# Earlier issue of the adaptive-modulation products for the first two heads of each attention tile on the tensor engine

A Trainium2 kernel in raw Bass, reviewed for correctness before it was run.

## The reference

~~~python
import math
import jax
import jax.numpy as jnp
from jax import lax
import numpy as np
D_MODEL = 1024
BATCH = 1
SEQ = 1024
DEPTH = 2
GRID_W = 64
CTX_LEN = 256
ROPE_BASE = 10000.0
A_HEADS = 4
A_DQK = D_MODEL // (8 * A_HEADS)
A_DV = 2 * A_DQK
A_WIDTH = A_HEADS * A_DV
A_QK = A_HEADS * 2 * A_DQK
Q_BLOCK = 128
B_HEADS = 4
B_DK = D_MODEL // (4 * B_HEADS)
B_DV = D_MODEL // (4 * B_HEADS)
B_WIDTH = B_HEADS * B_DV
B_QK = B_HEADS * B_DK
RET_CHUNK = 128
RET_LOG_GAMMA = tuple(math.log(1.0 - 2.0 ** (-5 - h)) for h in range(B_HEADS))
C_GROUPS = 4
C_WIDTH = D_MODEL // 4
C_GW = C_WIDTH // C_GROUPS
POOL_WINDOWS = (2, 4, 8, 16)
D_WIDTH = D_MODEL // 4
CONV_K = 31
MIX_WIDTH = A_WIDTH + B_WIDTH + C_WIDTH + D_WIDTH
D_FF = ((8 * D_MODEL + 3 * 256 - 1) // (3 * 256)) * 256
COL_SIZES = (A_QK, A_WIDTH, B_QK, B_WIDTH, A_QK, B_QK, B_WIDTH, B_WIDTH, C_WIDTH, 2 * D_WIDTH)
CTX_COLS = A_QK + A_WIDTH + B_QK + B_WIDTH
IN_COLS = sum(COL_SIZES)
kernel_name = 'hybrid_diffusion_parallel_groups'
def _rms_norm(x, g, eps=1e-6):
    xf = x.astype(jnp.float32)
    y = xf * lax.rsqrt(jnp.mean(xf * xf, axis=-1, keepdims=True) + eps)
    return (y * g.astype(jnp.float32)).astype(x.dtype)
def _layer_norm(x, g, b, eps=1e-5):
    xf = x.astype(jnp.float32)
    mu = jnp.mean(xf, axis=-1, keepdims=True)
    var = jnp.mean(jnp.square(xf - mu), axis=-1, keepdims=True)
    y = (xf - mu) * lax.rsqrt(var + eps) * g.astype(jnp.float32) + b.astype(jnp.float32)
    return y.astype(x.dtype)
def _modulate(h, shift, scale):
    return h * (1 + scale) + shift
def _split_cols(u):
    parts, start = [], 0
    for size in COL_SIZES:
        if start >= u.shape[-1]:
            break
        parts.append(u[..., start:start + size])
        start += size
    return parts
def _axial_rope(row, col, d, dtype):
    n_freq = d // 4
    inv = ROPE_BASE ** (-jnp.arange(n_freq, dtype=jnp.float32) / n_freq)
    ang = jnp.concatenate([row.astype(jnp.float32)[:, None] * inv,
                           col.astype(jnp.float32)[:, None] * inv], axis=-1)
    return jnp.cos(ang).astype(dtype), jnp.sin(ang).astype(dtype)
def _apply_rope(x, cos, sin):
    x1, x2 = jnp.split(x, 2, axis=-1)
    return jnp.concatenate([x1 * cos - x2 * sin, x1 * sin + x2 * cos], axis=-1)
def _heads_qk(u):
    b, t, _ = u.shape
    return u.reshape(b, t, A_HEADS, 2, A_DQK).transpose(0, 2, 3, 1, 4)
def _heads_v(u, n_heads):
    b, t, w = u.shape
    return u.reshape(b, t, n_heads, w // n_heads).transpose(0, 2, 1, 3)
def _diff_attend(q, k, v, lam):
    s = jnp.einsum('bhcqd,bhckd->bhcqk', q, k, preferred_element_type=jnp.float32) * (A_DQK ** -0.5)
    p = jax.nn.softmax(s, axis=-1)
    w = p[:, :, 0] - lam * p[:, :, 1]
    return jnp.einsum('bhqk,bhkd->bhqd', w.astype(v.dtype), v)
def _diff_attn_blocks(q, k_all, v_all, lam):
    b, h, _, t, d = q.shape
    nb = t // Q_BLOCK
    qb = q.reshape(b, h, 2, nb, Q_BLOCK, d).transpose(3, 0, 1, 2, 4, 5)
    out = lax.map(lambda qi: _diff_attend(qi, k_all, v_all, lam), qb)
    return out.transpose(1, 2, 0, 3, 4).reshape(b, h, t, A_DV)
def _diff_head_out(o, g, lam_init):
    b, h, t, dv = o.shape
    o = _rms_norm(o.transpose(0, 2, 1, 3), g, eps=1e-5) * (1.0 - lam_init)
    return o.reshape(b, t, h * dv)
def _chunk(x):
    b, h, t, d = x.shape
    return x.reshape(b, h, t // RET_CHUNK, RET_CHUNK, d)
def _ret_scan(kc, vc, s0):
    c = kc.shape[3]
    lg = jnp.asarray(RET_LOG_GAMMA, jnp.float32)
    j = jnp.arange(c, dtype=jnp.float32)
    w_end = jnp.exp(lg[:, None] * (c - 1.0 - j))
    kv = jnp.einsum('bhncd,hc,bhnce->nbhde', kc.astype(jnp.float32), w_end,
                    vc.astype(jnp.float32))
    chunk_decay = jnp.exp(lg * c)[None, :, None, None]
    def step(s, kv_n):
        return chunk_decay * s + kv_n, s
    s_fin, s_prev = lax.scan(step, s0, kv)
    return s_prev, s_fin
def _ret_out(qc, kc, vc, s_prev):
    c = qc.shape[3]
    lg = jnp.asarray(RET_LOG_GAMMA, jnp.float32)
    j = jnp.arange(c, dtype=jnp.float32)
    dist = j[:, None] - j[None, :]
    dmat = jnp.where(dist >= 0, jnp.exp(lg[:, None, None] * jnp.maximum(dist, 0.0)), 0.0)
    qf, kf, vf = qc.astype(jnp.float32), kc.astype(jnp.float32), vc.astype(jnp.float32)
    scores = jnp.einsum('bhncd,bhnmd->bhncm', qf, kf) * dmat[None, :, None]
    y = jnp.einsum('bhncm,bhnme->bhnce', scores, vf)
    cross_decay = jnp.exp(lg[:, None] * (j + 1.0))
    y = y + jnp.einsum('bhncd,nbhde->bhnce', qf, s_prev) * cross_decay[None, :, None, :, None]
    b, h, n, _, dv = y.shape
    return y.reshape(b, h, n * c, dv)
def _retention(q, k, v, s0):
    qc, kc, vc = _chunk(q), _chunk(k), _chunk(v)
    s_prev, s_fin = _ret_scan(kc, vc, s0)
    return _ret_out(qc, kc, vc, s_prev), s_fin
def _head_layer_norm(y, dtype, eps=1e-6):
    b, h, t, d = y.shape
    mu = jnp.mean(y, axis=-1, keepdims=True)
    var = jnp.mean(jnp.square(y - mu), axis=-1, keepdims=True)
    yn = (y - mu) * lax.rsqrt(var + eps)
    return yn.transpose(0, 2, 1, 3).reshape(b, t, h * d).astype(dtype)
def _pool_mixer(u, w_pool_l, s_pool_l):
    b, t, cw = u.shape
    uf = u.astype(jnp.float32)
    csum = jnp.concatenate([jnp.zeros((b, 1, cw), jnp.float32), jnp.cumsum(uf, axis=1)], axis=1)
    pos = jnp.arange(t)
    parts = []
    for g, w in enumerate(POOL_WINDOWS):
        lo = jnp.clip(pos - w // 2, 0, t)
        hi = jnp.clip(pos + w - w // 2, 0, t)
        cs = csum[..., g * C_GW:(g + 1) * C_GW]
        mean = (cs[:, hi] - cs[:, lo]) / (hi - lo).astype(jnp.float32)[None, :, None]
        parts.append(mean - uf[..., g * C_GW:(g + 1) * C_GW])
    d = jnp.stack(parts, axis=2)
    y = jnp.einsum('btgc,gce->btge', d, w_pool_l.astype(jnp.float32)).reshape(b, t, cw)
    return (y * s_pool_l.astype(jnp.float32)).astype(u.dtype)
def _conformer_conv(u, conv_w_l, conv_b_l, ln_g_l, ln_b_l, w_pw2_l):
    a, g = jnp.split(u, 2, axis=-1)
    h = a * jax.nn.sigmoid(g)
    h = lax.conv_general_dilated(h, conv_w_l, window_strides=(1,),
                                 padding=[(CONV_K // 2, CONV_K // 2)],
                                 dimension_numbers=('NWC', 'WIO', 'NWC'),
                                 feature_group_count=D_WIDTH) + conv_b_l
    h = _layer_norm(h, ln_g_l, ln_b_l)
    return jax.nn.silu(h) @ w_pw2_l
def _swiglu(h, wg, wu, wd):
    return (jax.nn.silu(h @ wg) * (h @ wu)) @ wd
def _mixing(u_lat, u_ctx, w_in_l, w_out_l, lam, lam_init, g_subln_l, w_pool_l, s_pool_l,
            conv_w_l, conv_b_l, conv_ln_g_l, conv_ln_b_l, w_conv_out_l, rope_a, rope_b, last):
    dtype = u_lat.dtype
    bsz = u_lat.shape[0]
    p_lat = u_lat @ w_in_l
    p_ctx = u_ctx @ (w_in_l[:, :CTX_COLS] if last else w_in_l)
    kA_l, vA_l, kB_l, vB_l, qA_l, qB_l, gF_l, gB_l, pool_l, glu_l = _split_cols(p_lat)
    pc = _split_cols(p_ctx)
    qA = _apply_rope(_heads_qk(qA_l), *rope_a)
    kA_ctx = _heads_qk(pc[0])
    vA_ctx = _heads_v(pc[1], A_HEADS)
    kA_all = jnp.concatenate([kA_ctx, _apply_rope(_heads_qk(kA_l), *rope_a)], axis=3)
    vA_all = jnp.concatenate([vA_ctx, _heads_v(vA_l, A_HEADS)], axis=2)
    yA_lat = _diff_head_out(_diff_attn_blocks(qA, kA_all, vA_all, lam), g_subln_l, lam_init)
    k_scale = B_DK ** -0.5
    qB = _apply_rope(_heads_v(qB_l, B_HEADS), *rope_b)
    kB = _apply_rope(_heads_v(kB_l, B_HEADS), *rope_b) * k_scale
    vB = _heads_v(vB_l, B_HEADS)
    kB_ctx = _heads_v(pc[2], B_HEADS) * k_scale
    vB_ctx = _heads_v(pc[3], B_HEADS)
    s0 = jnp.zeros((bsz, B_HEADS, B_DK, B_DV), jnp.float32)
    flip = lambda t: jnp.flip(t, axis=2)
    if last:
        s_cf = _ret_scan(_chunk(kB_ctx), _chunk(vB_ctx), s0)[1]
        s_cb = _ret_scan(_chunk(flip(kB_ctx)), _chunk(flip(vB_ctx)), s0)[1]
    else:
        qB_ctx = _heads_v(pc[5], B_HEADS)
        yf_c, s_cf = _retention(qB_ctx, kB_ctx, vB_ctx, s0)
        yb_c, s_cb = _retention(flip(qB_ctx), flip(kB_ctx), flip(vB_ctx), s0)
        yB_ctx = (jax.nn.silu(pc[6]) * _head_layer_norm(yf_c, dtype)
                  + jax.nn.silu(pc[7]) * _head_layer_norm(flip(yb_c), dtype))
    yf = _retention(qB, kB, vB, s_cf)[0]
    yb = flip(_retention(flip(qB), flip(kB), flip(vB), s_cb)[0])
    yB_lat = jax.nn.silu(gF_l) * _head_layer_norm(yf, dtype) + jax.nn.silu(gB_l) * _head_layer_norm(yb, dtype)
    yC_lat = _pool_mixer(pool_l, w_pool_l, s_pool_l)
    yD_lat = _conformer_conv(glu_l, conv_w_l, conv_b_l, conv_ln_g_l, conv_ln_b_l, w_conv_out_l)
    y_lat = jnp.concatenate([yA_lat, yB_lat, yC_lat, yD_lat], axis=-1) @ w_out_l
    if last:
        return y_lat, None
    yA_ctx = _diff_head_out(_diff_attend(_heads_qk(pc[4]), kA_ctx, vA_ctx, lam), g_subln_l, lam_init)
    yC_ctx = _pool_mixer(pc[8], w_pool_l, s_pool_l)
    yD_ctx = _conformer_conv(pc[9], conv_w_l, conv_b_l, conv_ln_g_l, conv_ln_b_l, w_conv_out_l)
    y_ctx = jnp.concatenate([yA_ctx, yB_ctx, yC_ctx, yD_ctx], axis=-1) @ w_out_l
    return y_lat, y_ctx
def setup_inputs(seed: int = 0) -> dict:
    key = jax.random.key(seed)
    ks = jax.random.split(key, 28)
    L, D = DEPTH, D_MODEL
    def nrm(k, shape, s):
        return jax.random.normal(k, shape, jnp.float32) * s
    def gain(k, shape):
        return 1.0 + 0.1 * jax.random.normal(k, shape, jnp.float32)
    return {
        'x': nrm(ks[0], (BATCH, SEQ, D), 1.0),
        'c': nrm(ks[1], (BATCH, D), 1.0),
        'ctx': nrm(ks[2], (BATCH, CTX_LEN, D), 1.0),
        'c_ctx': nrm(ks[3], (D,), 1.0),
        'w_ada': nrm(ks[4], (L, D, 6 * D), 0.5 * D ** -0.5),
        'b_ada': nrm(ks[5], (L, 6 * D), 0.02),
        'g_pre_mix': gain(ks[6], (L, D)),
        'g_post_mix': gain(ks[7], (L, D)),
        'g_pre_ffn': gain(ks[8], (L, D)),
        'g_post_ffn': gain(ks[9], (L, D)),
        'w_in': nrm(ks[10], (L, D, IN_COLS), D ** -0.5),
        'w_out': nrm(ks[11], (L, MIX_WIDTH, D), MIX_WIDTH ** -0.5),
        'lam_q1': nrm(ks[12], (L, A_DQK), 0.1),
        'lam_k1': nrm(ks[13], (L, A_DQK), 0.1),
        'lam_q2': nrm(ks[14], (L, A_DQK), 0.1),
        'lam_k2': nrm(ks[15], (L, A_DQK), 0.1),
        'g_subln': gain(ks[16], (L, A_DV)),
        'w_pool': nrm(ks[17], (L, C_GROUPS, C_GW, C_GW), C_GW ** -0.5),
        's_pool': 0.5 + 0.1 * jax.random.normal(ks[18], (L, C_WIDTH), jnp.float32),
        'conv_w': nrm(ks[19], (L, CONV_K, 1, D_WIDTH), CONV_K ** -0.5),
        'conv_b': nrm(ks[20], (L, D_WIDTH), 0.02),
        'conv_ln_g': gain(ks[21], (L, D_WIDTH)),
        'conv_ln_b': nrm(ks[22], (L, D_WIDTH), 0.02),
        'w_conv_out': nrm(ks[23], (L, D_WIDTH, D_WIDTH), D_WIDTH ** -0.5),
        'w_ffn_gate': nrm(ks[24], (L, D, D_FF), D ** -0.5),
        'w_ffn_up': nrm(ks[25], (L, D, D_FF), D ** -0.5),
        'w_ffn_down': nrm(ks[26], (L, D_FF, D), D_FF ** -0.5),
    }
def reference(x, c, ctx, c_ctx, w_ada, b_ada, g_pre_mix, g_post_mix, g_pre_ffn, g_post_ffn,
              w_in, w_out, lam_q1, lam_k1, lam_q2, lam_k2, g_subln, w_pool, s_pool,
              conv_w, conv_b, conv_ln_g, conv_ln_b, w_conv_out, w_ffn_gate, w_ffn_up, w_ffn_down):
    t_len = x.shape[1]
    ROWS = t_len // GRID_W
    row = jnp.repeat(jnp.arange(ROWS, dtype=jnp.int32), GRID_W)
    col = jnp.tile(jnp.arange(GRID_W, dtype=jnp.int32), ROWS)
    rope_a = _axial_rope(row, col, A_DQK, x.dtype)
    rope_b = _axial_rope(row, col, B_DK, x.dtype)
    sc = jax.nn.silu(c)
    scc = jax.nn.silu(c_ctx)
    h_lat, h_ctx = x, ctx
    for l in range(DEPTH):
        last = l == DEPTH - 1
        mod_lat = (sc @ w_ada[l] + b_ada[l])[:, None, :]
        mod_ctx = (scc @ w_ada[l] + b_ada[l])[None, None, :]
        sm, cm, gm, sf, cf, gf = jnp.split(mod_lat, 6, axis=-1)
        sm_c, cm_c, gm_c, sf_c, cf_c, gf_c = jnp.split(mod_ctx, 6, axis=-1)
        lam_init = 0.8 - 0.6 * math.exp(-0.3 * l)
        lam = (jnp.exp(jnp.sum(lam_q1[l] * lam_k1[l]).astype(jnp.float32))
               - jnp.exp(jnp.sum(lam_q2[l] * lam_k2[l]).astype(jnp.float32)) + lam_init)
        u_lat = _modulate(_rms_norm(h_lat, g_pre_mix[l]), sm, cm)
        u_ctx = _modulate(_rms_norm(h_ctx, g_pre_mix[l]), sm_c, cm_c)
        y_lat, y_ctx = _mixing(u_lat, u_ctx, w_in[l], w_out[l], lam, lam_init, g_subln[l],
                               w_pool[l], s_pool[l], conv_w[l], conv_b[l], conv_ln_g[l],
                               conv_ln_b[l], w_conv_out[l], rope_a, rope_b, last)
        h_lat = h_lat + gm * _rms_norm(y_lat, g_post_mix[l])
        f_lat = _swiglu(_modulate(_rms_norm(h_lat, g_pre_ffn[l]), sf, cf),
                        w_ffn_gate[l], w_ffn_up[l], w_ffn_down[l])
        h_lat = h_lat + gf * _rms_norm(f_lat, g_post_ffn[l])
        if not last:
            h_ctx = h_ctx + gm_c * _rms_norm(y_ctx, g_post_mix[l])
            f_ctx = _swiglu(_modulate(_rms_norm(h_ctx, g_pre_ffn[l]), sf_c, cf_c),
                            w_ffn_gate[l], w_ffn_up[l], w_ffn_down[l])
            h_ctx = h_ctx + gf_c * _rms_norm(f_ctx, g_post_ffn[l])
    return h_lat
_drawn_inputs = setup_inputs
def setup_inputs(seed=0):
    import zlib
    import numpy as np
    out = dict(_drawn_inputs(seed))
    spreads = {}
    factors = {'lam_q1': 26.857,
     'lam_k1': 5.361,
     'lam_q2': 8.0,
     'lam_k2': 200.0,
     'conv_b': 8.0,
     'conv_ln_g': 2.724,
     'conv_ln_b': 35.899,
     'g_subln': 3.816,
     's_pool': 3.522}
    for name, (base, spread) in spreads.items():
        noise = np.random.default_rng([zlib.crc32(name.encode()), seed]).standard_normal(out[name].shape)
        drawn = base * np.exp(spread * noise) if base else spread * noise
        out[name] = jnp.asarray(drawn.astype(out[name].dtype))
    for name, factor in factors.items():
        out[name] = (out[name] * factor).astype(out[name].dtype)
    return out
~~~

## The kernel before

This version passed the check below.

Parts that the change does not touch are left out, as marked.

~~~python
import math
from contextlib import ExitStack
import numpy as np
import concourse.bass as bass
from concourse import mybir
ALU = mybir.AluOpType
ACT = mybir.ActivationFunctionType
AX = mybir.AxisListType
F32 = mybir.dt.float32
F16 = mybir.dt.float16
P = 128
D = 1024
KD = D // P
LAYERS = 2
CTX, LAT = 256, 1024
TOK = CTX + LAT
NTILE = TOK // P
CT = CTX // P
DFF = 2816
NF = DFF // P
FPARTS = (8, 6, 8)
NIN = 22
HA, DQ, DV = 4, 32, 64
HB, DK = 4, 64
TAPS, HALF = 31, 15
PADW = HALF + CTX + HALF + LAT + HALF
SEG = ((HALF, 0, CTX), (2 * HALF + CTX, CTX, LAT))
WS, XS = 64.0, 16.0
UNS = 1.0 / (WS * XS)
H, U, G, Y = 0, 8, 16, 24
CD_UNITS, B_UNITS, A_UNITS = 6, 10, 6
LAYER_UNITS = NIN + 2 * KD + 4 * FPARTS[0] + KD * (len(FPARTS) + 1)
LAM_INIT = [0.8 - 0.6 * math.exp(-0.3 * l) for l in range(LAYERS)]
LOG_GAMMA = [math.log(1.0 - 2.0 ** (-5 - h)) for h in range(HB)]
SCORE = DQ ** -0.5 / (XS * XS)
SMALLS = {"g_pre": KD * 2, "g_post": KD * 2, "conv_w": 2 * TAPS, "conv_b": 2, "ln_g": 2, "ln_b": 2,
          "s_pool": 2, "g_sub": 1}
SM_AT = {}
# ... lines 39 to 42 left out
SM_W = _at
# ... lines 44 to 57 left out
STEPS = norm_steps()
H_STEPS = [s for s in STEPS if s[0] % 2 == 0]
Y_STEPS = [s for s in STEPS if s[0] % 2]
# ... lines 61 to 89 left out
def build(nc, a, out):
    with ExitStack() as ctx:
        def sb(name, shape, dt=F32):
            return ctx.enter_context(nc.sbuf_tensor(name, shape, dt))
        def sem(name):
            return ctx.enter_context(nc.semaphore(name))
        R = sb("R", [P, 32, TOK])
        X = sb("X", [P, 4 * PADW])
# ... lines 98 to 103 left out
        SW = sb("SW", [P, 768])
        T = sb("T", [P, 1024])
# ... lines 106 to 121 left out
        PS = ctx.enter_context(nc.psum_tensor("PS", [P, 8, 512], F32))
        R16 = R[:, :, :].rearrange("p r t -> p (r t)").bitcast(F16).rearrange("p (r t) -> p r t", r=32)
        PSF = PS[:, :, :].rearrange("p b t -> p (b t)")
# ... lines 125 to 156 left out
        RB = R[:, 18:20, :].rearrange("p r t -> p (r t)")
# ... lines 158 to 164 left out
        KV_BANKS = ((7, 4), (5, 2))
# ... lines 166 to 169 left out
        AO = R[:, U + 7, 0:768].rearrange("p (i h e) -> p i h e", i=3, h=HA)
# ... lines 171 to 179 left out
        PAIRS = KD // 2
        PER_LAYER = dict(
# ... lines 182 to 194 left out
        S = {n: sem(n) for n in
# ... lines 196 to 203 left out
        ring_landed = [sem(f"ring_landed{j}") for j in range(3)]
        S |= {n: sem(n) for n in "scores nbias maxed exps w wt_ps wt pv pv_out".split()}
        X16 = X[:, :].bitcast(F16)
        STACK_BANKS = (6, 7, 0, 3)
        VALUE_BANKS = (1, 4, 2, 5)
# ... lines 209 to 214 left out
        TILE_TURNS = 3
        TAIL = 2
# ... lines 217 to 232 left out
        def a_out_at(l, n, turn):
            end = lambda n, turn: TILE_TURNS * n + (2 * turn - 1)
            before = end(n, 0) if turn else end(n - 1, 1)
            return [c for c, x in sorted(a_done(l).items()) if before < x <= end(n, turn)]
        def a_tile(l, v):
            c = next(c for c, (w, _, _, _, last) in enumerate(a_chunks(l)) if w == v and last)
# ... lines 239 to 271 left out
        UK = gemm_list()
# ... lines 273 to 275 left out
        h_save = nc.dram_tensor("h_save", (KD, P, TOK), F32, kind="Internal").ap()
        R_H16 = R16[:, H:H + KD, :].rearrange("p r t -> p (r t)")
        R_Y = R[:, Y:Y + KD, :].rearrange("p r t -> p (r t)")
# ... lines 279 to 291 left out
        SAVED = ((0,), (1,), (2,), (3,), (4,), (5,), (6,), (7,))
        PRODUCTS = (0, "t2", "t3", "t1", "t4", 2, 3)
        READ = (None, 1, 2, 4, 5, 6, 7)
        S_SUMS = X[:, 3200:3200 + 2048].rearrange("p (s k m) -> p s k m", s=4, k=PAIRS)
        S_OF = {1: 1, 2: 2, 3: 0, 6: 3}
        S_RAW = {0: (0, 0), 4: (1, PAIRS), 5: (0, PAIRS)}
# ... lines 298 to 316 left out
        def s_free(nf, t):
            before = [x for x in range(t) if s_slot(nf, x) == s_slot(nf, t)]
            return before[-1] if before else None
        block = ctx.enter_context(nc.Block())
        def by_head(col0, half):
            return rtab[:, col0 + 4 * half:col0 + 4 * half + 4].rearrange("p (h e) -> p h e", e=1).to_broadcast([P, HB, 64])
        heads = lambda ap: ap.rearrange("p (h e) -> p h e", h=HB)
        B_ORDER = [1, 0] + list(range(NTILE - 1, CT - 1, -1))
# ... lines 325 to 337 left out
        OUT_SLOTS = ({"sum1": 0, "root1": 1, "rows": ((), (), (0, 1, 2, 3), (4, 5, 6, 7), (), (), (), ()),
# ... lines 339 to 341 left out
        END_SLOTS = dict(OUT_SLOTS[0], u=((),) * 6 + ((0, 1, 2), (3, 4)))
        GATE_SLOTS = {"sum1": 0, "root1": 1, "spread1": 2,
# ... lines 344 to 346 left out
        LAST_SLOTS = {"sum1": 0, "root1": 1, "rows": ((), (), (0, 1, 2), (3, 4, 5), (6, 7), (), (), ()),
# ... lines 348 to 374 left out
        ADA_FIRST = 2 * KD
        SUM_AT = 3
        ADA_GROUP = 4
        ADA_PER = (3, 4)
        ADA_FFN = 3 * KD
        ADA_SLOTS = (3, 2)
        ADA_COL = TOK
        ADA_STEPS = ({0: (0,), 1: (1,), 3: (2,)}, {0: (0,), 1: (1,), 2: (2,), 3: (3,)})
# ... lines 383 to 401 left out
        def _(sp):
# ... lines 403 to 409 left out
            for i in range(ADA_FIRST):
                if i >= KD:
                    sp.wait_ge(S["ada_used"], i - KD + 1)
                sp.dma_start(R[:, G + i, 0:1024].rearrange("p (k m) -> p k m", k=KD), a["w_ada"][i]
                             ).then_inc(ada_landed[i % KD], 16)
            def modulation(i, j):
                sp.wait_ge(S["ada_used"], i + (ADA_F0 - 1))
                sp.dma_start(ffn_ring[j].rearrange("p (k m) -> p k m", k=KD),
# ... lines 418 to 437 left out
            for l in range(LAYERS):
# ... lines 439 to 502 left out
                for q, nf in enumerate(FPARTS):
                    gu, down = a["w_gu"][l][2 * f0:2 * (f0 + nf)], a[f"w_down{q}"][l]
                    if q == 0:
# ... lines 506 to 513 left out
                        if l == 0:
# ... lines 515 to 517 left out
                            for j in range(2):
                                modulation(j, j)
                            stream(unit0(l, "gu", q, 1) + 2, 2 * nf - 2, KD, gu[2:2 * nf], lambda r, j: modulation(2 * r + (2 + j), j))
                            stream(unit0(l, "down", q), KD, nf, down, lambda r, j: modulation(2 * r + (2 * nf + j), j))
                        else:
                            stream(unit0(l, "gu", q, 1) + 2, 2 * nf - 2, KD, gu[2:2 * nf])
# ... lines 524 to 554 left out
        def _(pe):
# ... lines 556 to 618 left out
                    gemm_unit(i + u0, j, K, row0, t0, rows_from if first else None, t1, half_of)
                    then(i, j, r)
                pairs(pe, n, body, start=int(u0 == 0 or rows_from is not None or first_unit is not None))
            def per_token(k):
                inst, a0, a1 = STEPS[k]
                if inst % 2:
                    pe.wait_ge(S["y_sq_used"], (KD - 1) * (Y_STEPS.index(STEPS[k]) + 1))
                else:
                    pe.wait_ge(S["h_sq_used"], (KD - 1) * (H_STEPS.index(STEPS[k]) + 1))
                for x in range((a1 - a0) // P):
                    last = mm(PS[:, 7, x:x + 1], xrow(0)[:, a0 + x * P:a0 + (x + 1) * P], ones[:, 0:1], start=True, stop=True)
                last.then_inc(S["sumsq"], 1)
            def end_sums(k, then=None):
                inst, a0, a1 = STEPS[k]
                ready, used, n = ("y_sq_ready", "y_sq_used", Y_STEPS.index(STEPS[k])) if inst % 2 else \
                    ("h_sq_ready", "h_sq_used", H_STEPS.index(STEPS[k]))
                rows = (0, KD - 1) if inst % 2 else range(KD)
                for d in rows:
                    if inst % 2 and d == 0:
                        pe.wait_ge(S[used], (KD - 1) * n + KD - 2)
                    else:
                        pe.wait_ge(S[ready], KD * n + d + 1)
                    src = xrow(2 + d % 2 if d else 0)
                    for x in range((a1 - a0) // P):
                        last = mm(PS[:, 7, x:x + 1], src[:, a0 + x * P:a0 + (x + 1) * P], ones[:, 0:1],
                                  start=(d == 0 and x == 0), stop=(d == KD - 1 and x == (a1 - a0) // P - 1))
                    if d:
                        last.then_inc(S[used], 1)
                    if then:
                        then(d)
            def spread(k):
                inst, a0, a1 = STEPS[k]
                pe.wait_ge(S["diag"], k + 1)
                at = spread_to(k)
                for c0, c1 in spans(a0, a1):
                    last = mm(PSF[:, at + c0 - a0:at + c1 - a0], ones[:, :], xrow(1)[:, c0:c1], start=True, stop=True)
                last.then_inc(S["spread"], 1)
            def norm_hook(i, slots, k):
                if i == slots["sum1"]:
                    per_token(k)
                if i == slots.get("spread1", slots["root1"]):
                    spread(k)
                if i == slots["sum2"]:
                    per_token(k + 1)
                if i == slots["root2"]:
                    spread(k + 1)
            def ada_part(dst, w):
                for k in range(KD):
                    b = 32 * (k % 4)
                    last = mm(dst[b:b + 32, :], cpad[:, 2 * k:2 * k + 32], w[:, k * P:(k + 1) * P],
                              start=(k < 4), stop=(k >= 4))
                last.then_inc(S["ada_used"], 1)
            def ada_final(unit, dst):
                pe.wait_ge(S["ada_rows"], unit + (evacuated(0) + 1))
                mm(dst, ada_rows, pick, start=True, stop=True).then_inc(S["ada_done"], 1)
            def ffn_modulation(i, j, turn):
                if not (isinstance(i, int) and i == 0):
                    ada_final(i + (ADA_F0 - 1), PSF[:, bass.ds(2 * i + (7 * 512 - 2), 2)])
                pe.wait_ge(ffn_ring_landed[j], 16 * turn + 16)
                ada_part(PS[:, 6, 0:P], ffn_ring[j])
            def strassen(l, q, nf):
                u = unit0(l, "down", q)
                done, read = s_base(l, q, 7), s_base(l, q, 7)
                pe.wait_ge(S["t_lo"], at("t_lo", l + 1))
                for t in range(7 * nf):
                    p, b = divmod(t, 7)
                    tokens = PRODUCTS[b]
                    pe.wait_ge(S["s_lo"], done + t + 1)
                    prev = s_free(nf, t)
                    if prev is None:
                        pe.wait_ge(S["slot_free"], u - 1 if t == 0 else u)
                        if s_slot(nf, t) == 3 and l == 0 and q == 1:
                            pe.wait_ge(S["vec_ready"], 3)
                    elif prev % 7 == 0:
                        pe.wait_ge(S["s_first"], s_base(l, q, 1) + prev // 7 + 1)
                    else:
                        pe.wait_ge(S["s_read"], read + 7 * (prev // 7) + READ[prev % 7])
                    j, k0 = s_place(nf, t)
                    for k in range(PAIRS):
                        for x, (w, part) in enumerate(((whi, 0), (whi, 1), (wlo, 0))):
                            for o, n, cols in pieces(l):
                                if isinstance(tokens, str):
                                    row = t_item(l, 4 * k + int(tokens[1]) - 1, part)[:, o:o + n]
                                else:
                                    c = cols[tokens % 2]
                                    row = half_row(U + k + (PAIRS if tokens >= 2 else 0), part, c, c + n, l)
                                last = mm(s_bank(nf, t, o, n), w[:, j, k0 + k, :], row,
                                          start=(k == 0 and x == 0), stop=(k == PAIRS - 1 and x == 2))
                    last.then_inc(S["s_done"], 1)
            def down_first(l, q, nf, t0, t1):
                pe.wait_ge(S["s_read"], s_base(l, q, 7) + 7 * (nf - 1) + READ[4])
                gemm_unit(unit0(l, "down", q), 0, nf, G, t0, s_base(l, q, 2), t1, ready=("s_low", 2))
                pe.wait_ge(S["s_read"], s_base(l, q, 7) + 7 * nf)
            def attend(l, run, t_first, nt, nk):
                s, before = (lambda n: S[n]), (lambda n: heads_before(l, run, n))
                groups = key_groups(nk)
                NG, keys, done = len(groups), nk * P, tiles_before(l, run)
                def scores(r, h, c, shape=None):
                    n = 4 * r + h
                    if not (isinstance(r, int) and n == 0):
                        pe.wait_ge(s("exps"), 2 * n + (c - 1) + before("exps"))
                    if shape is not None:
                        modulation_end(*shape)
                    for k0 in range(0, keys, 512):
                        k1 = min(k0 + 512, keys)
                        if c and k0 == 1024 and not (isinstance(r, int) and n < 2):
                            pe.wait_ge(s("wt"), NG * n - NG + before("wt"))
                        last = mm(slot(c)[:, k0:k1], Qst[:, 2 * h + c, bass.ds((t_first + r) * P, P)],
                                  Kst[:, 2 * h + c, k0:k1], start=True, stop=True)
                    last.then_inc(s("scores"), 1)
                def turn(r, h, p):
                    n = 4 * r + h
                    k0, m = groups[p]
                    if p == 0:
                        pe.wait_ge(s("w"), n + 1 + before("w"))
                    if p == 2:
                        pe.wait_ge(s("exps"), (2 * n + 4 if not (isinstance(r, int) and n == 4 * nt - 1) else 2 * n + 2) + before("exps"))
                    elif not (isinstance(r, int) and n == 0 and p == 0):
                        pe.wait_ge(s("wt"), NG * n + p + before("wt"))
                    o = turned(p, m * P)
                    for i in range(m):
                        last = nc.tensor.transpose(o[:, i * P:(i + 1) * P],
                                                   Wt[h % 2][:, (k0 + i) * P:(k0 + i + 1) * P], ident[:, :])
                    last.then_inc(s("wt_ps"), 1)
                def values(r, h, p):
                    n = 4 * r + h
                    k0, m = groups[p]
                    pe.wait_ge(s("wt"), NG * n + (p + 1) + before("wt"))
                    for i in range(m):
                        k, b = k0 + i, DV * ((k0 + i) % 2)
                        last = mm(pv_head[b:b + DV, :], vtok[:, k, h * DV:(h + 1) * DV],
                                  WTb(h, p)[:, i * P:(i + 1) * P], start=(k < 2), stop=(k >= nk - 2))
                    last.then_inc(s("pv"), 1)
                def token_major(r):
                    pe.wait_ge(s("pv_out"), 4 * r + HA + before("pv_out"))
                    for h in range(HA):
                        last = mm(o_cols[:, h * DV:(h + 1) * DV], headT[:, h, :], halfsum, start=True, stop=True)
                    last.then_inc(S["o_ps"], 1)
                def modulation(r, h):
                    for i in ada_step(l, run, h):
                        j = i % ADA_SLOTS[l]
                        pe.wait_ge(ring_landed[j], 16 * (l + 1) * r + (LAT // P * 16 * l + 16 * (i // ADA_SLOTS[l] + 1)))
                        ada_part(PS[:, 7, P:2 * P], ring[j])
                def modulation_end(r, h):
                    for i in ada_step(l, run, h):
                        ada_final(ADA_PER[l] * r + (ada0(l) + i), PSF[:, bass.ds(2 * ADA_PER[l] * r + (ADA_COL + 2 * i), 2)])
                def turn_out(r):
                    pe.wait_ge(S["o_norm"], r + (done + 1))
                    for j in range(2):
                        last = nc.tensor.transpose(o_cols[:, j * P:(j + 1) * P],
                                                   AO[:, 2, :, :].rearrange("p h e -> p (h e)")[:, j * P:(j + 1) * P],
                                                   ident[:, :])
                    last.then_inc(S["ot_ps"], 1)
                def tile(r, first=False, last=False):
                    for h in range(HA):
                        two = h >= 2 or not first
                        if two:
                            for p in range(1, NG):
                                turn(*back(r, h, 2), p)
                        scores(r, h, 1)
                        if h == 2 and not first:
                            token_major(r - 1)
                        if h == 3 and not first:
                            pe.wait_ge(s("pv_out"), 4 * r + 1 + before("pv_out"))
                            turn_out(r - 1)
                        if h or not first:
                            turn(*back(r, h, 1), 0)
                        if h < HA - 1 or not last:
                            scores(*((r, h + 1) if h < HA - 1 else (r + 1, 0)), 0, back(r, h, 1) if h or not first else None)
                        else:
                            pe.wait_ge(s("exps"), 8 * nt - 1 + before("exps"))
                            modulation_end(r, h - 1)
                        if h > 2 or not first:
                            pe.wait_ge(s("pv_out"), 4 * r + (h - 2) + before("pv_out"))
                        if h == 2 and not first:
                            pe.wait_ge(S["o_sum"], r + done)
                        if h == 3 and not first:
                            pe.wait_ge(S["ot_done"], r + done)
                        modulation(r, h)
                        if two:
                            for p in range(NG):
                                values(*back(r, h, 2), p)
                scores(0, 0, 0)
                tile(0, first=True)
                if nt > 2:
                    with pe.Fori(1, nt - 1) as r:
                        tile(r)
                tile(nt - 1, last=True)
                modulation_end(nt - 1, HA - 1)
                for h in (HA - 2, HA - 1):
                    if h == HA - 1:
                        turn(nt - 1, h, 0)
                    for p in range(1, NG):
                        turn(nt - 1, h, p)
                    pe.wait_ge(s("pv_out"), 4 * nt - HA + h + before("pv_out"))
                    for p in range(NG):
                        values(nt - 1, h, p)
                token_major(nt - 1)
                turn_out(nt - 1)
            pe.wait_ge(S["smalls"], 64)
            pe.wait_ge(S["csil"], 1)
            pe.wait_ge(S["small_const"], 4)
            for q in range(ADA_FIRST // ADA_GROUP):
                if q == SUM_AT:
                    per_token(0)
                for x in range(ADA_GROUP):
                    i = ADA_GROUP * q + x
                    pe.wait_ge(ada_landed[i % KD], 16 * (i // KD + 1))
                    ada_part(PS[:, 3 + q, x * P:(x + 1) * P], R[:, G + i, 0:KD * P])
            spread(0)
            pe.wait_ge(S["pick"], 1)
            for q in range(ADA_FIRST // ADA_GROUP):
                pe.wait_ge(S["ada_rows"], q + 1)
                for x in range(ADA_GROUP):
                    i = ADA_GROUP * q + x
                    mm(PS[:, 3, 2 * i:2 * i + 2], R[:, G + i, KD * P:KD * P + P], pick, start=True, stop=True
                       ).then_inc(S["ada_done"], 1)
            for l in range(LAYERS):
                t0 = first_tok(l)
                sp0 = spans(t0)
                u0 = unit0(l, "in")
                pe.wait_ge(S["inv"], step_of(4 * l, int(l > 0)) + 1)
                if l:
                    c1 = halves(l - 1)[0][1]
                    gemm_pair(u0, t0, TOK, rows_before(4 * l, 1), ((c1, t0 + 512), (t0 + 512, TOK)), open_at=(c1,))
                else:
                    gemm_pair(u0, t0, TOK, 0, spans(t0))
                gemm(u0 + 2, CD_UNITS - 2, KD, U, t0)
                pe.wait_ge(S["u_done"], rows_before(4 * l + 2, 0))
                gemm(u0 + 6, 4, KD, U, 0)
                pe.wait_ge(S["cd_tab"], at("cd_tab", l) + 64)
                for i in range(6):
                    gemm_unit(u0 + 10 + i, i % 2, KD, U, t0)
                    for m, (row, c0, c1) in rope_turn(l, i):
                        pe.wait_ge(S["slot_free"], u0 + (8 if row < G + 4 else 12))
                        if m >= 2:
                            pe.wait_ge(S["roped"], at("roped", l) + m - 1)
                        mm(PS[:, 6 + m % 2, 0:c1 - c0], perm[:, :], R[:, row, c0:c1],
                           start=True, stop=True).then_inc(S["roped_ps"], 1)
                def chunk_gone(c):
                    v, _, _, _, last = chunks[c]
                    if last:
                        pe.wait_ge(S["slot_free"], u0 + v + 1)
                    else:
                        pe.wait_ge(S["a_out"], at("a_out", l) + a_inner(l, c) + 1)
                def a_steps(steps):
                    for c, k in steps:
                        v, c0, c1, first, end = chunks[c]
                        if k == 0 and first:
                            pe.wait_ge(S["w_lo"], u0 + v + 1)
                        if k == 0 and c >= 3:
                            chunk_gone(c - 2)
                        for q, (w, part) in enumerate(((whi, 0), (whi, 1), (wlo, 0))):
                            last = mm(PS[:, a_bank(c), 0:c1 - c0], w[:, v % 2, k, :], hl(U + k, part, c0, c1),
                                      start=(k == 0 and q == 0), stop=(k == KD - 1 and q == 2))
                        if k == KD - 1:
                            last.then_inc(S["units" if end else "a_ps"], 1)
                def pool_products(n0, n1):
                    for n in range(n0, n1):
                        j, (c0, c1) = n // len(sp0), sp0[n % len(sp0)]
                        if n >= 2:
                            pe.wait_ge(S["pool_done"], at("pool_done", l) + n - 1)
                        mm(PS[:, 6 + n % 2, 0:c1 - c0], wpool[:, j, :], R[:, Y + 2 + j, c0:c1],
                           start=True, stop=True).then_inc(S["pool_ps"], 1)
                pe.wait_ge(S["conv"], at("conv", l) + TAPS * 2 * len(segs(l)))
                pe.wait_ge(S["slot_free"], u0 + 15)
                for c0, c1 in sp0:
                    for j in range(2):
                        last = mm(slot(0, t0)[:, c0 - t0:c1 - t0], ones[:, :], R[:, Y + 6 + j, c0:c1],
                                  start=(j == 0), stop=(j == 1))
                last.then_inc(S["mean_ps"], 1)
                pe.wait_ge(S["slot_free"], u0 + 16)
                gemm_unit(u0 + 16, 0, KD, U, 0, into=1)
                pe.wait_ge(S["cd_sq"], at("cd_sq", l) + 2)
                for c0, c1 in sp0:
                    for j in range(2):
                        last = mm(slot(0, t0)[:, c0 - t0:c1 - t0], ones[:, :], xrow(j)[:, c0:c1],
                                  start=(j == 0), stop=(j == 1))
                last.then_inc(S["var_ps"], 1)
                pe.wait_ge(S["pooled"], at("pooled", l) + 2)
                pe.wait_ge(S["roped"], at("roped", l) + len(rope_chunks(l)))
                pool_products(0, 2)
                pe.wait_ge(S["slot_free"], u0 + 17)
                gemm_unit(u0 + 17, 1, KD, U, 0, into=1)
                pool_products(2, 4)
                pe.wait_ge(S["slot_free"], u0 + 18)
                chunks = a_chunks(l)
                a_steps([(0, k) for k in range(KD)])
                pe.wait_ge(S["silu"], at("silu", l) + 2)
                pe.wait_ge(S["a_out"], at("a_out", l) + 1)
                for e in range(2):
                    for c, (c0, c1) in enumerate(sp0):
                        for k in range(2):
                            last = mm(PS[:, e * len(sp0) + c, 0:c1 - c0], wpw[:, k, e * P:(e + 1) * P], xrow(k)[:, c0:c1],
                                      start=(k == 0), stop=(k == 1))
                        last.then_inc(S["pw_ps"], 1)
                pool_products(4, 2 * len(sp0))
                def tok_turn(i):
                    t = B_ORDER[i]
                    if i == 0:
                        pe.wait_ge(S["roped"], at("roped", l) + len(rope_chunks(l)))
                        pe.wait_ge(S["pw_done"], at("pw_done", l) + 2 * len(sp0))
                        pe.wait_ge(S["pool_done"], at("pool_done", l) + 2 * len(sp0))
                    elif i >= 2:
                        pe.wait_ge(S["k_tok"], at("k_tok", l) + i - 1)
                    for q, row in enumerate((G + 2, G + 3, G, G + 1)):
                        last = nc.tensor.transpose(PS[:, (6, 3)[i % 2], q * P:(q + 1) * P], R[:, row, t * P:(t + 1) * P],
                                                   ident[:, :])
                    last.then_inc(S["tr_ps"], 1)
                def products(i):
                    pe.wait_ge(S["vw"], at("vw", l) + i + 1)
                    pe.wait_ge(S["vw_fwd"], at("vw_fwd", l) + i + 1)
                    pe.wait_ge(S["k_tok"], at("k_tok", l) + i + 1)
                    if i >= 2:
                        pe.wait_ge(S["state"], at("state", l) + i - 1)
                        pe.wait_ge(S["kv_fwd"], at("kv_fwd", l) + fwd_products(i - 2))
                    for dr, vw in enumerate((T[:, 512:1024], vw_fwd)):
                        for q in range(2):
                            if (i < NTILE - 1, B_ORDER[i] < NTILE - 1)[dr]:
                                last = mm(PS[:, KV_BANKS[dr][i % 2], q * P:(q + 1) * P],
                                          T[:, (i % 2) * 256 + q * P:(i % 2) * 256 + (q + 1) * P],
                                          vw[:, (i % 2) * 256 + q * P:(i % 2) * 256 + (q + 1) * P], start=True, stop=True)
                    last.then_inc(S["kv_ps"], 1)
                tok_turn(0)
                for i in range(NTILE):
                    if i + 1 < NTILE:
                        tok_turn(i + 1)
                    products(i)
                tq = t0 // P
                def inner_scores(t):
                    if t == tq:
                        pe.wait_ge(S["state"], at("state", l) + NTILE - 1)
                        pe.wait_ge(S["kv_fwd"], at("kv_fwd", l) + NTILE - 1)
                    else:
                        pe.wait_ge(S["masked"], at("masked", l) + t - tq)
                    for h in range(HB):
                        b, q = 64 * (h % 2), h // 2
                        last = mm(PS[:, 4 * (h % 2), q * P:(q + 1) * P], R[b:b + 64, G + q, t * P:(t + 1) * P],
                                  R[b:b + 64, G + 4 + q, t * P:(t + 1) * P], start=True, stop=True)
# ... lines 958 to 1074 left out
        def _(act):
            A = nc.scalar.activation
# ... lines 1077 to 1188 left out
            def attend(l, run, t_first, nt, nk):
                s, before = (lambda n: S[n]), (lambda n: heads_before(l, run, n))
                groups = key_groups(nk)
                NG, keys, done = len(groups), nk * P, tiles_before(l, run)
                def exps(r, h, c):
                    n = 4 * r + h
                    if c:
                        act.wait_ge(s("maxed"), n + 1 + before("maxed"))
                        own.link(A(nbias[:, h % 2, c:c + 1], smax[:, h % 2, c:c + 1], ACT.Copy, scale=-SCORE))
                    else:
                        act.wait_ge(s("nbias"), n + 1 + before("nbias"))
                    if not (isinstance(r, int) and n < 2):
                        act.wait_ge(s("w"), n - 1 + before("w"))
                    A((P1, P2)[c][h % 2][:, 0:keys], slot(c)[:, 0:keys], ACT.Exp, scale=SCORE,
                      bias=nbias[:, h % 2, c:c + 1], accum_out=den[:, h % 2, c:c + 1]).then_inc(s("exps"), 1)
                def wt_copy(r, h, p):
                    n = 4 * r + h
                    w = groups[p][1] * P
                    act.wait_ge(s("wt_ps"), NG * n + (p + 1) + before("wt_ps"))
                    if p or not (isinstance(r, int) and n < 2):
                        if not (isinstance(r, int) and n == 0):
                            act.wait_ge(s("pv"), (NG * n + (p + 1 - (NG if p else 2 * NG))) + before("pv"))
                    A(WTb(h, p)[:, 0:w], turned(p, w), ACT.Copy).then_inc(s("wt"), 1)
                def pv_copy(r, h):
                    headed(r, h)
                    if not (isinstance(r, int) and r == 0):
                        act.wait_ge(S["o_ps"], r + done)
                    A(headT[:, h, :], pv_head, ACT.Copy).then_inc(s("pv_out"), 1)
                def out_hi(r):
                    act.wait_ge(S["ot_ps"], r + (done + 1))
                    A(hlr(Y, 2, 0, (t_first + r) * P, P), o_cols.rearrange("p (j t) -> p j t", j=2),
                      ACT.Copy, scale=sm(l, "g_sub")).then_inc(S["ot_hi"], 1)
                def headed(r, h):
                    act.wait_ge(s("pv"), NG * (4 * r + h + 1) + before("pv"))
                def modulation_rows(r, h):
                    for i in ada_step(l, run, h):
# ... lines 1225 to 1501 left out
        def _(dve):
            TS, TT, STT = nc.vector.tensor_scalar, nc.vector.tensor_tensor, nc.vector.scalar_tensor_tensor
            RED = nc.vector.tensor_reduce
# ... lines 1505 to 1670 left out
            def attend(l, run, t_first, nt, nk):
                s, before = (lambda n: S[n]), (lambda n: heads_before(l, run, n))
                groups = key_groups(nk)
                NG, keys, done = len(groups), nk * P, tiles_before(l, run)
                def maxima(r, h, c):
                    n = 4 * r + h
                    dve.wait_ge(s("scores"), 2 * n + (c + 1) + before("scores"))
                    red = RED(smax[:, h % 2, c:c + 1], slot(c)[:, 0:keys], AX.X, ALU.max)
                    if c:
# ... lines 1680 to 1682 left out
                def bias(r, h, maximum):
                    n = 4 * r + h
                    own.reach(maximum)
                    if not (isinstance(r, int) and n < 2):
                        dve.wait_ge(s("exps"), 2 * n - 3 + before("exps"))
                    TS(nbias[:, h % 2, 0:1], smax[:, h % 2, 0:1], -SCORE, lamv[:, 12 + l:13 + l],
                       ALU.mult, ALU.add).then_inc(s("nbias"), 1)
                def inverse(r, h):
                    dve.wait_ge(s("exps"), 2 * (4 * r + h) + 2 + before("exps"))
                    return own.mark(nc.vector.reciprocal(rec[:, h, :], den[:, h % 2, :]))
                def combine(r, h, inverted, norm=None):
# ... lines 1694 to 1701 left out
                    if not (isinstance(r, int) and n < 2):
                        dve.wait_ge(s("wt_ps"), NG * n - NG + before("wt_ps"))
                    STT(Wt[h % 2][:, 0:keys], P2[h % 2][:, 0:keys], beta[:, 0:1], P1[h % 2][:, 0:keys],
                        ALU.mult, ALU.add).then_inc(s("w"), 1)
# ... lines 1706 to 1745 left out
                out_lo(nt - 1)
            def modulation(group, first, n, col):
                dve.wait_ge(S["ada_done"], first + n)
                dve.wait_ge(S["b_ada"], 16 * group + 16)
# ... lines 1750 to 1793 left out
            inverse_root(0)
            modulation(0, 0, ADA_FIRST, 1536)
            for j in range(2):
                lo_part(j, j, KD)
            scale_rows(0)
            for l in range(LAYERS):
# ... lines 1800 to 1802 left out
                NS = len(segs(l))
# ... lines 1804 to 1910 left out
                NQ = NTILE - tq
# ... lines 1912 to 2003 left out
                for run, t_first, nt, nk in attend_runs(l):
                    attend(l, run, t_first, nt, nk)
                modulation(2 * l + 1, ada0(l), ADA_PER[l] * (LAT // P), ADA_COL)
                dve.wait_ge(S["vec_ready"], 2 * l + 2)
                (x0, x1), (y0, y1) = halves(l)
# ... lines 2009 to 2018 left out
                for q, nf, h, a0, a1, done in ffn_passes(l):
# ... lines 2020 to 2059 left out
                    if q < last_q:
                        units(unit0(l, "down", q), KD, down_evac, first_blocks)
                        if l == 0 and q == 0:
                            modulation(2, ADA_F0, ADA_FFN, 7 * 512)
                        continue
                    if l == 0:
# ... lines 2066 to 2097 left out
        def _(pool):
            TT = nc.gpsimd.tensor_tensor
# ... lines 2100 to 2241 left out
def _tables():
# ... lines 2243 to 2245 left out
    def rope(d):
# ... lines 2247 to 2251 left out
        C[:, CTX:] = np.tile(np.concatenate([c, c]), (P // d, 1))
        Sn[:, CTX:] = np.tile(np.concatenate([-s, s]), (P // d, 1))
# ... lines 2254 to 2293 left out
def layout(i):
    L = LAYERS
# ... lines 2296 to 2324 left out
def kernel(**inputs):
# ... lines 2326 to 2329 left out
    aps = {k: nc.dram_tensor("in_" + k, v.shape, mybir.dt.from_np(v.dtype), kind="ExternalInput").ap() for k, v in arrays.items()}
    out = nc.dram_tensor("out", (KD, P, LAT), F32, kind="ExternalOutput").ap()
# ... lines 2332 to 2336 left out
~~~

## The change

In the attention loop the tensor engine also computes slices of the adaptive-modulation product from weights that arrive through a small ring. The change issues these products for heads 0 and 1 directly after the head's second score product, so that they fill tensor-engine time while the softmax engines work. Outside the first tile it takes the same `pv_out` wait along to the new place. Heads 2 and 3 stay where they were, because they must also follow the `o_sum` and `ot_done` waits.

~~~diff
--- before.py
+++ after.py
@@ -775,8 +775,12 @@
                         if two:
                             for p in range(1, NG):
                                 turn(*back(r, h, 2), p)
                         scores(r, h, 1)
+                        if h < 2:
+                            if not first:
+                                pe.wait_ge(s("pv_out"), 4 * r + (h - 2) + before("pv_out"))
+                            modulation(r, h)
                         if h == 2 and not first:
                             token_major(r - 1)
                         if h == 3 and not first:
                             pe.wait_ge(s("pv_out"), 4 * r + 1 + before("pv_out"))
@@ -793,9 +797,10 @@
                         if h == 2 and not first:
                             pe.wait_ge(S["o_sum"], r + done)
                         if h == 3 and not first:
                             pe.wait_ge(S["ot_done"], r + done)
-                        modulation(r, h)
+                        if h >= 2:
+                            modulation(r, h)
                         if two:
                             for p in range(NG):
                                 values(*back(r, h, 2), p)
                 scores(0, 0, 0)
~~~

## The check

The check is the build for the chip, then a run in the instruction-level simulator with its race detector on. The run must end, and the outputs must be finite and agree with the reference within bounds. The ways it can end:

A. it passes
B. a data race: two accesses to the same memory (SBUF, PSUM or DRAM) that nothing orders, a PSUM bank conflict among them
C. a semaphore race: a wait that different increments can meet, or an increment or clear that is not ordered with a wait and can change what the wait sees
D. deadlock or hang: instructions wait on each other for ever, whether the build finds the cycle, the simulator stops, or the run times out
E. NaN or inf turns up in an output or on the way
F. wrong values: finite, but they differ from the reference by more than the check allows
G. a read of memory that was never written or still holds another tile's data, or an access out of bounds
H. the build refuses the kernel: no space, an operand or instruction that the hardware rules do not allow, or a check of the builder such as low-precision accumulation
I. the chip stops the program with an error

## The review, before the run

Let n = 4r + h.

**Old and new order.** In the old step n, `scores(next, 0, back(r, h, 1))` called `modulation_end` for step n-1. Its `ada_final` waits for `S["ada_rows"]`, which says that ScalarE has emptied `PS[:, 7, P:2 * P]`. Only then did `modulation(r, h)` write those columns again. For h < 2 the write now comes before that wait. The `ada_rows` wait and the in-order position after the previous `ada_final` are both lost, so another edge must replace them.

**Later tiles (`first` false).** The moved wait is `pv_out >= n - 2`, meaning head n-3 has been copied out.
- `token_major(r - 1)` at h = 2 writes `o_cols` after `pv_out >= 4r`, also n-2 and also ahead of `modulation_end`. If `o_cols` lies in bank 7, the passing version already needs ScalarE to read the rows of step n-1 before the `pv_copy` of head n-3. The moved wait then covers the PSUM overwrite.
- `ada_rows` in SBUF: `headed` is a separate helper and suggests that the row copy of step n waits for `pv` of head n-2. Those products follow `modulation_end(n-1)` in PE order, so this looks safe.
- `o_cols` from h = 2 and 3 was released by `o_sum` and `ot_done` in the previous tile.
- Deadlock: heads 2 and 3 already wait for n-2 at this position, so the same count at h = 0 and 1 should not form a cycle.

**First tile, h = 1: least trusted.** `if not first` skips the wait and no `values` have run.
- PE order is scores(0,0,0), scores(0,0,1), modulation(0,0), scores(0,1,0), scores(0,1,1), modulation(0,1), and only then `modulation_end(0, 0)`.
- The exps waits before modulation(0,1) are 2·1-1 = 1 and 2·1+0 = 2, plus `before`. They prove only that ScalarE finished the two exponentials of head 0.
- modulation(0,0) originally came after scores(0,1,0), so its row copy on ScalarE most naturally follows exps(0,0,1). Nothing then orders that read before modulation(0,1) restarts the same 128 columns with `start=(k < 4)`.
- `ring_landed` concerns the weights only. Both layers have units at h = 0 and h = 1 (`ADA_STEPS`), so the pair occurs in each latent run.
- The SBUF side is exposed too. `ada_used` for (0,1) now fires before `ada_final` of (0,0) has read `ada_rows`. No earlier `pv` exists to hold back the second row copy.

**First tile, h = 0, layer 0.** The context run ends with `turn_out(nt - 1)` into `o_cols`.
- The `o_sum` and `ot_done` waits before bank 7 writes indicate that `o_cols` is in bank 7. `out_hi`, and probably `out_lo`, read it.
- Formerly modulation(0,0) followed scores(0,1,0), which waits for the first latent exps. That put it behind `out_hi` in ScalarE order, and behind `out_lo` through `nbias`.
- Now, inside the latent run's `attend`, only scores(0,0,0) and scores(0,0,1) precede it, and neither has an exps wait at n = 0. A PE write to bank 7 is therefore unordered with those reads, unless a wait between the two runs, in lines left out here, orders them. The Trainium skill's "PSUM — Partial Sum Buffer" counts such accesses to one bank and quadrant as a collision even at disjoint columns.

**Checked and sound.**
- Each product is still issued once per (r, h), so totals of `ada_used`, `ada_rows` and `ada_done` are unchanged.
- Ring slots are still freed by `ada_used`, in the same unit order.
- `ada_final` keeps its destination in bank 2 and its place after the exps wait.
- Shapes, dtypes and start/stop flags are unchanged.
- No `pv_head` accumulation group is open at the new place. The `values` groups of the previous step have closed.

**Doubt.** ScalarE's tile order is not shown. A row copy placed before exps(0,0,1) would close the PSUM overwrite at h = 1, but not the bank 7 case at h = 0. Values could also come out wrong, but the race detector should report the missing order first.

A 6%, B 84%, C 2%, D 3%, E 0.5%, F 3.5%, G 0.5%, H 0.3%, I 0.2%.

Forecast: B.

## The result

The version failed with a data race.

~~~text
PsumBankConflict: PSUM bank conflict (core 0): PE WRITE(PS) and the earlier Activation READ(PS) both use PSUM bank 7, partitions 0-31, and nothing orders them: the earlier instruction is Activation instruction #373 and engine PE is only synchronized with Activation instructions through #372. Two engines may not access one 2048-byte PSUM bank within the same 32-partition quadrant at the same time, reads included and whether or not their bytes overlap (here partitions 0-127 on Activation and 0-31 on PE): the bank is one single-ported RAM per partition and the hardware does not arbitrate. On trn2 the NEFF runs to completion and NRT reports TRAINIUM_NC_ERROR_TYPE_PSUM_COLLISION (NRT_EXEC_COMPLETED_WITH_ERR, code 1004), a colliding read can return corrupted data and a colliding Activation or DVE write is mostly dropped; measured for every pairing of a PE write, an Activation read or write and a DVE read or write in one block, clean across quadrants and across banks. Order the two with a semaphore wait, or put them on different banks. (neuron-cc's scheduler fences such pairs, in a pass concourse does not run; Tile serializes the accesses to each PSUM bank.)
Prior Instruction I-17039 : ACT Activation wait:S[ada_used]>=17 out=[dt.float32@SW_set+512:[[768, 128], [1, 128]]] in=[dt.float32@PS_set+3712:[[4096, 128], [1, 128]], 0, 1, 0] func=ActivationFunctionType.Copy  update:S[ada_rows]++1
Current Instruction I-3921 :  PE Matmult wait:S[ring_landed1]>=16 out=[dt.float32@PS_set+3712:[[4096, 32], [1, 128]]] in=[dt.float32@X_set+3584:[[5300, 128], [1, 128]], dt.float32@cpad_set:[[48, 128], [1, 32]]] start_tensor_calc=True stop_tensor_calc=False tile_size=(128, 32) tile_position=(0, 0) 
~~~

## The repair

A later version passed the same check. Against the failing version:

~~~diff
--- before.py
+++ after.py
@@ -770,21 +770,21 @@
                                                    ident[:, :])
                     last.then_inc(S["ot_ps"], 1)
                 def tile(r, first=False, last=False):
                     for h in range(HA):
                         two = h >= 2 or not first
                         if two:
                             for p in range(1, NG):
                                 turn(*back(r, h, 2), p)
                         scores(r, h, 1)
-                        if h < 2:
-                            if not first:
-                                pe.wait_ge(s("pv_out"), 4 * r + (h - 2) + before("pv_out"))
+                        early = h < 2 and not first
+                        if early:
+                            pe.wait_ge(s("pv_out"), 4 * r + (h - 2) + before("pv_out"))
                             modulation(r, h)
                         if h == 2 and not first:
                             token_major(r - 1)
                         if h == 3 and not first:
                             pe.wait_ge(s("pv_out"), 4 * r + 1 + before("pv_out"))
                             turn_out(r - 1)
                         if h or not first:
                             turn(*back(r, h, 1), 0)
                         if h < HA - 1 or not last:
@@ -792,19 +792,19 @@
                         else:
                             pe.wait_ge(s("exps"), 8 * nt - 1 + before("exps"))
                             modulation_end(r, h - 1)
                         if h > 2 or not first:
                             pe.wait_ge(s("pv_out"), 4 * r + (h - 2) + before("pv_out"))
                         if h == 2 and not first:
                             pe.wait_ge(S["o_sum"], r + done)
                         if h == 3 and not first:
                             pe.wait_ge(S["ot_done"], r + done)
-                        if h >= 2:
+                        if not early:
                             modulation(r, h)
                         if two:
                             for p in range(NG):
                                 values(*back(r, h, 2), p)
                 scores(0, 0, 0)
                 tile(0, first=True)
                 if nt > 2:
                     with pe.Fori(1, nt - 1) as r:
                         tile(r)
~~~

## Which parts matter

Each of these was run through the same check:

- only the part of the repair at lines 779 to 781 (from `if h < 2:`) of the failing version: deadlocked ("DeadlockException: Deadlock detected! / simulate(): machine quiescent with 18 timeline(s) still parked — deadlock: /   core 0 I-17003: parked on SemWait { wait: SyncWait { sync_type: semaphore, id: 107, ant_name: Some("ada_used"), wait_mode: sem_ge_imm, wait_value: Some(17), wait_reg: None }, receive_overhead_ns: 8 }")

## Why

**The two instructions.** The tool's own numbers identify both.

- The ScalarE read waits for `S[ada_used]>=17`. The opening loop on the tensor engine calls `ada_part` 4 × 4 = 16 times, and each call increments `ada_used` once. Number 17 is the next unit, `modulation(0, 0)` of layer 0. Its address, `PS_set+3712`, is 7·512 + 128, so the instruction copies out `PS[:, 7, P:2 * P]` and increments `ada_rows`.
- The PE write waits for `S[ring_landed1]>=16`. In `modulation`, j = i % 3 = 1 and 16·(i // 3 + 1) = 16 with r = 0 and l = 0, so i = 1. `ADA_STEPS[0]` gives unit 1 to h = 1. The write is therefore `modulation(0, 1)` in the first tile, restarting the same 128 columns at partitions 0-31.

**What ordered them before.** The old h = 1 step of the first tile ran:

1. `scores(0, 0 + 1, 1)` and `turn(0, 0, 0)`;
2. `scores(0, 2, 0, (0, 0))`, which calls `modulation_end(0, 0)`, and so `ada_final` with `pe.wait_ge(S["ada_rows"], ...)`;
3. `modulation(0, 1)`.

The `ada_rows` wait says that ScalarE has copied unit 0's columns out of the bank.

**What the change does.** The new `if h < 2:` block puts `modulation(r, h)` right after `scores(r, h, 1)`, ahead of that wait. The replacement edge, the `pv_out` wait, stands under `if not first:`, so tile 0 gets none. The last ScalarE count that PE has waited for is then `exps` ≥ 2·1 + 0 = 2 plus `before`, which covers the two exponentials of head 0. The message says that PE is synchronized "through #372" and that the row copy is #373. That fits a row copy coming straight after those exponentials, though ScalarE's tile order is not printed.

**The repair.** `early = h < 2 and not first` keeps the early place for later tiles only, with their `pv_out` wait. `if not early:` issues the first tile's heads 0 and 1 at the old place, which for head 1 is after `modulation_end(0, 0)`. This restores the `ada_rows` wait ahead of `modulation(0, 1)`, so it cures the fault and does not merely silence the check. Folding the inner `if not first:` into `early` changes nothing for later tiles.

**Both hunks are needed.** With only the first hunk, `if h >= 2:` remains, so the first tile never issues units 0 and 1. The run deadlocked with a timeline parked on `ada_used` ≥ 17, the wait that the row copy of unit 0 has. In PE order the next `ada_part` is `modulation(0, 3)`, late in the h = 3 step. Before it, in the h = 1 step, stands `scores(0, 2, 0, (0, 0))`. This waits for `exps`, and then for `ada_rows`, which needs that row copy. So PE cannot reach the increment. The message does not show at which of these waits PE stopped. The second hunk alone uses a name that nothing defines (not run).

**Not settled.** It is not shown whether h = 0 of the first tile could have stayed early: the repair moves both heads back, and no run separates them. The race on the SBUF rows, which `ada_final` of unit 0 reads while the second row copy may write them, is plausible but was not reported. The repair restores the old order there too.

## On a chip

Yes, where the two overlap in time. The PSUM page of the Trainium skill says that a tensor-engine write against a ScalarE read in one bank and quadrant raises an error, lets the run finish with status 1004 and can give the reader wrong data. By the code, a PE that ran ahead would also overwrite unit 0's sums with unit 1's before they are copied out, since both use the same columns.

## The review in hindsight

The review forecast the right letter and named the pair that the tool reported. The deciding step was listing what the old position gave: "The `ada_rows` wait and the in-order position after the previous `ada_final` are both lost, so another edge must replace them." It then asked tile by tile which edge did so, and at h = 1 of the first tile found only exps counts 1 and 2.

The second suspicion is weaker than its wording. "A PE write to bank 7 is therefore unordered with those reads" rests on `o_cols` lying in bank 7, on the context run coming directly before and on no wait standing between the two runs, and the lines that would settle these are not printed. The run got past `modulation(0, 0)`, since the row copy waiting for `ada_used` 17 had executed, and the tool reported the h = 1 pair. So that case is not confirmed.

Closing later tiles was right as far as the check goes: the repaired version keeps them early behind `pv_out` and passed.

## What to carry to other kernels

When a PSUM write moves earlier in an engine's program, list every wait it used to stand behind, including waits buried in helpers such as `modulation_end` inside `scores`, and find the edge that replaces each one. Work the peeled first trip separately: a replacement wait guarded by "not first" leaves that trip without that edge. When a repair takes an instruction out of one place under a condition, check that the other place issues it under the exact complement, or it may be issued not at all or twice, and waits that count its increments go wrong; here the increments vanished and the run deadlocked.
